# Transformer block: three attention branches, gated mixing and feed-forward layer

A Trainium2 kernel in Tile, and a series of changes to it. Each change is traced through the code, then its result is given.

The kernel projects the normalised input into heads, spills them to DRAM, and runs three attention branches in turn before gating, mixing and the feed-forward layer. Large matrix products split each fp32 operand into a high and a low `F32R` part and sum the three leading products in PSUM. In branch A, `queries_keys` prepares `QS`, `KA` and `KB` for one head. Each of four `pair` steps then forms the scores of two query blocks, reduces them on VectorE, exponentiates on ScalarE, transposes on TensorE and multiplies by `vH` and `vL`. The next head's operands are traced at pair `A_PRE`, and slots of each tag go to tiles in the order of their first writes, with data dependencies ordering the engines.

## The inputs

The reference program's inputs, by name, type and shape:

~~~text
x: float32 [1, 1024, 1024]
mem: float32 [1, 256, 1024]
norm_mix: float32 [1, 1024]
w_in: float32 [1, 1024, 6656]
w_gate: float32 [1, 1024, 3072]
b_gate: float32 [1, 3072]
a_q_norm: float32 [1, 64]
a_k_norm: float32 [1, 64]
a_lambda_q1: float32 [1, 64]
a_lambda_k1: float32 [1, 64]
a_lambda_q2: float32 [1, 64]
a_lambda_k2: float32 [1, 64]
a_subln: float32 [1, 128]
b_q_norm: float32 [1, 128]
b_k_norm: float32 [1, 128]
mem_norm: float32 [1, 1024]
w_mem_kv: float32 [1, 1024, 1024]
c_q_norm: float32 [1, 128]
c_k_norm: float32 [1, 128]
w_branch: float32 [1, 3, 512, 1024]
w_out: float32 [1, 1024, 1024]
norm_ffn: float32 [1, 1024]
w_ffn_gate: float32 [1, 1024, 2816]
w_ffn_up: float32 [1, 1024, 2816]
w_ffn_down: float32 [1, 2816, 1024]
~~~

## The kernel

This version passes the check below. Parts that the changes do not touch are left out, as marked.

~~~python
import math
from contextlib import ExitStack
import concourse.bass as bass
import concourse.tile as tile
from concourse import mybir
from concourse.masks import make_identity
from concourse._compat import with_exitstack
F32 = mybir.dt.float32
F32R = mybir.dt.float32r
F16 = mybir.dt.float16
I32 = mybir.dt.int32
AF = mybir.ActivationFunctionType
ALU = mybir.AluOpType
AX = mybir.AxisListType
PSUM = bass.MemoryType.PSUM
DRAM = bass.MemoryType.DRAM
P = 128
D = 1024
T = 1024
KT = D // P
NMEM = 256
AH = 4
BH = 4
DFF = 2816
NF = DFF // P
EPS = 1e-6
LAMBDA_INIT = 0.8 - 0.6
BIG = 1e30
XN = 6
NATB = 2
A_PRE = 1
G_C0, G_C, G_A0, G_A, G_B0, G_B = 1, 0.25, 4, 0.5, 13, 0.65
SLOPE_A = [2.0 ** (-8.0 * (i + 1) / AH) for i in range(AH)]
SLOPE_B = [2.0 ** (-8.0 * (i + 1) / 12) for i in range(12)]
UNITS = ([(h, 4 + h) for h in range(4)] + [(8, 9), (10, 11)] + [(12 + n, 24 + n) for n in range(12)]
         + [(36 + h, 40 + h) for h in range(4)] + [(44, 45), (46, 47)])
U_AQK, U_AV, U_BQK, U_BV = 0, 4, 6, 18
PK_NMIX, PK_NMEM, PK_NFFN, PK_BG = 0, 8, 16, 24
PK_AQ, PK_AK, PK_SUB, PK_BQ, PK_BK, PK_CQ, PK_CK = range(48, 55)
PK_LAM = 56
PK_COLS = PK_LAM + 4 * 64
@with_exitstack
def hybrid_block_kernel(ctx: ExitStack, tc: tile.TileContext, x, xT, mem, w_ab, w_cq, w_kv,
                        w_gate, w_br, w_out, w_fg, w_fu, w_fd, pk_d, strip_d, bias0_d, bias1_d, bias2_d, out):
    nc = tc.nc
    def pool(name, bufs=1, space=None, stack=ctx):
        kw = {} if space is None else {"space": space}
        return stack.enter_context(tc.tile_pool(name=name, bufs=bufs, **kw))
    def rsqrt(tp, val, mean, shape, tag):
        v, y, t = (tp.tile(shape, F32, name=m) for m in (tag + "v", tag + "y", tag + "t"))
        nc.vector.tensor_scalar(out=v, in0=val, scalar1=mean, scalar2=EPS, op0=ALU.mult, op1=ALU.add)
        nc.vector.tensor_scalar(out=t.bitcast(I32), in0=v.bitcast(I32), scalar1=1, scalar2=None,
                                op0=ALU.logical_shift_right)
        nc.vector.tensor_scalar(out=y.bitcast(I32), in0=t.bitcast(I32), scalar1=-1, scalar2=0x5F3759DF,
                                op0=ALU.mult, op1=ALU.add)
        for _ in range(3):
            nc.vector.tensor_mul(t, y, y)
            nc.vector.scalar_tensor_tensor(out=t, in0=t, scalar=-0.5, in1=v, op0=ALU.mult, op1=ALU.mult)
            nc.vector.scalar_tensor_tensor(out=y, in0=t, scalar=1.5, in1=y, op0=ALU.add, op1=ALU.mult)
        return y
    def rsqrt2(tp, val, n, shape, names):
        z, t = (tp.tile(shape, F32, name=m) for m in names)
        nc.scalar.activation(t, val, AF.Ln, bias=cst[:, {64: 0, 128: 1, D: 3}[n]:][:, :1])
        nc.scalar.activation(z, t, AF.Exp, bias=cst[:, 2:3], scale=-0.5)
        nc.vector.tensor_mul(t, z, z)
        nc.vector.scalar_tensor_tensor(out=t, in0=val, scalar=n * EPS, in1=t, op0=ALU.add, op1=ALU.mult)
        nc.vector.scalar_tensor_tensor(out=z, in0=t, scalar=1.5, in1=z, op0=ALU.subtract, op1=ALU.mult, reverse0=True)
        return z
    nc.scalar.preload_act_table_set("natural_log_exp_and_others")
    dram = pool("dram", space=DRAM)
    spill = [dram.tile([P, 4, T], F32, name=f"spill{b}") for b in range(3)]
    const = pool("const")
    ident = const.tile([P, P], F32, name="ident")
    make_identity(nc, ident)
    pk = const.tile([P, PK_COLS], F32, name="pk")
    nc.sync.dma_start(out=pk, in_=pk_d)
    cst = const.tile([P, 4], F32, name="cst")
    for i, v in enumerate((64 * EPS, 128 * EPS, -0.5 * math.log(2.0), D * EPS)):
        nc.vector.memset(cst[:, i:i + 1], v)
    ones = const.tile([P, P], F32, name="ones")
    nc.vector.memset(ones, 1.0)
    gk = const.tile([P, 4], F32, name="gk")
    for i, (a, b, dh) in enumerate(((PK_AQ, PK_AK, 64), (PK_BQ, PK_BK, 128), (PK_CQ, PK_CK, 128))):
        nc.vector.scalar_tensor_tensor(out=gk[:, i:i + 1], in0=pk[:, a:a + 1], scalar=-2.0 * float(dh) ** 0.5,
                                       in1=pk[:, b:b + 1], op0=ALU.mult, op1=ALU.mult)
    nc.vector.tensor_scalar(out=gk[:, 3:4], in0=pk[:, PK_SUB:PK_SUB + 1], scalar1=(1.0 - LAMBDA_INIT) * 16.0,
                            scalar2=None, op0=ALU.mult)
    lams = const.tile([P, 4], F32, name="lams")
    nlam = lams[:, 3:4]
    wp = pool("wp")
    mmp = pool("mmp", 2, PSUM)
    def load_pieces(src, nk, cols):
        kp = 512 // cols
        pieces = []
        for k0 in range(0, nk, 2 * kp):
            kn = min(2 * kp, nk - k0)
            raw = wp.tile([P, 1024], F32, name="raw", bufs=3)[:, :kn * cols]
            nc.sync.dma_start(out=raw.rearrange("p (a b) -> p a b", b=cols), in_=src[:, k0:k0 + kn])
            for k1 in range(0, kn, kp):
                w = min(kp, kn - k1) * cols
                r = raw[:, k1 * cols:k1 * cols + w]
                wh = wp.tile([P, 512], F32R, name="wh", bufs=8)[:, :w]
                wl = wp.tile([P, 512], F32R, name="wl", bufs=8)[:, :w]
                nc.scalar.copy(wh, r)
                nc.gpsimd.tensor_sub(wl, r, wh.bitcast(F32))
                pieces.append((wh, wl))
        def at(k):
            i = (k % kp) * cols
            return [t[:, i:i + cols] for t in pieces[k // kp]]
        return at
    big = pool("big", 16)
    hT = [[big.tile([P, 2, 512], F32R, name="t4") for _ in range(KT)] for _ in range(2)]
    att = ctx.enter_context(ExitStack())
    spp = pool("spp", 3, PSUM, att)
    tpp = pool("tpp", 2, PSUM, att)
    opp = pool("opp", 1, PSUM, att)
    small = pool("small", 3, stack=att)
    def ps_tile(pl, name):
        return pl.tile([P, 512], F32, name=name)
    def project(lhs, pair, w):
        ps = ps_tile(mmp, "mm").rearrange("p (a b) -> p a b", a=2)
        for i in range(2):
            cols = slice((2 * pair + i) * P, (2 * pair + i + 1) * P)
            for kt in range(KT):
                wh, wl = w(kt)
                aH, aL = (lhs[kt][:, s, cols] for s in range(2))
                nc.tensor.matmul(ps[:, i], lhsT=aH, rhs=wh, start=kt == 0, stop=False)
                nc.tensor.matmul(ps[:, i], lhsT=aH, rhs=wl, start=False, stop=False)
                nc.tensor.matmul(ps[:, i], lhsT=aL, rhs=wh, start=False, stop=kt == KT - 1)
        return ps
    def product(ps, w, nk, rhs):
        for k in range(nk):
            wh, wl = w(k)
            rh, rl = rhs(k)
            nc.tensor.matmul(ps, lhsT=wh, rhs=rh, start=k == 0, stop=False)
            nc.tensor.matmul(ps, lhsT=wh, rhs=rl, start=False, stop=False)
            nc.tensor.matmul(ps, lhsT=wl, rhs=rh, start=False, stop=k == nk - 1)
        return ps
    def h_at(c):
        return lambda k: (hT[c][k][:, 0], hT[c][k][:, 1])
    def norm_rows(nat, n, width):
        nat = nat[:, :n]
        seg = 256 // width
        ss = small.tile([P, 16], F32, name="ss")[:, :n * seg]
        for i in range(0, n, 2):
            sq = natp.tile([P, 2, 256], F32, name="sq", bufs=1)
            nc.scalar.activation(sq, nat[:, i:i + 2], AF.Square)
            nc.vector.reduce_sum(ss[:, i * seg:(i + 2) * seg], sq.rearrange("p a (s b) -> p (a s) b", b=width), axis=AX.X)
        rs = rsqrt2(small, ss, width, [P, n * seg], [f"n{n * seg}{m}" for m in "zw"])
        v = nat.rearrange("p a (s b) -> p (a s) b", b=width)
        nc.gpsimd.tensor_mul(v, v, rs[:, :, None].broadcast_to([P, n * seg, width]))
    def rows(n):
        return natp.tile([P, 4, 256], F32, name="nat")[:, :n]
    def store(d, c, nat):
        nc.sync.dma_start(out=d[c], in_=nat)
    def load_rows(pl, d, c):
        nat = pl.tile([P, 4, 256], F32, name="nat", bufs=NATB)
        nc.sync.dma_start(out=nat, in_=d[c])
        return nat
    def transposes(blocks):
        tp = ps_tile(tpp, "tp")
        for i, b in enumerate(blocks):
            nc.tensor.transpose(out=tp[:, i * P:(i + 1) * P], in_=b, identity=ident)
        return tp
    proj = [dram.tile([2, P, 4, 256], F32, name=f"proj{u}") for u in range(len(UNITS))]
    proj_c = [dram.tile([2, P, 4, 256], F32, name=f"projc{u}") for u in range(2)]
    h12 = [dram.tile([P, 2, 512], F32, name=f"h12_{k}") for k in range(4)]
    vd = [dram.tile([16, 64, P], F32, name=f"vd{h}") for h in range(BH)]
# ... lines 169 to 171 left out
    ckT = kvp.tile([P, 4, NMEM], F32, name="ckT")
    cV = kvp.tile([P, 2, 512], F32, name="cV")
# ... lines 174 to 180 left out
    with ExitStack() as pst:
        tq = pool("tq", 12, stack=pst)
        if True:
            mT = []
            for k in range(KT // 2):
                t = tq.tile([P, 2, 512], F32R, name="t4")
                mT += [t[:, :, :NMEM], t[:, :, NMEM:]]
            def norm_transpose(src, ntile, pkcol, dst, xp):
                xs, ss = [], small.tile([P, 4], F32, name="pss")
                for i in range(ntile):
                    t = xp.tile([P, D], F32, name="xn", bufs=XN)
# ... lines 192 to 229 left out
        for k in range(4):
            nc.sync.dma_start(out=h12[k], in_=hT[1][k].bitcast(F32))
            full = []
            for i in range(2):
                full.append(lp.tile([P, 2, 512], F32, name="rawp", bufs=3))
# ... lines 235 to 238 left out
            ta, tb = (lp.tile([P, 2, 512], F32, name="ws", bufs=3) for _ in range(2))
# ... lines 240 to 244 left out
            for i, t in enumerate((t1, t2_, t3, t4_)):
                d = (big if i == 0 else tq).tile([P, 2, 512], F32R, name="t4")
# ... lines 247 to 250 left out
        def bank():
            turn[0] += 1
            pl, name = ((mmp, "mm"), (spp, "sp"), (spp, "sp"), (mmp, "mm"), (spp, "sp"), (opp, "op"))[turn[0] % 6]
            return ps_tile(pl, name).rearrange("p (a b) -> p a b", a=2)
        def project2(u):
            raws = []
            for i in range(4):
                pl, name = ((wp, "raw"), (lp, "rawp"))[i % 2]
                r = pl.tile([P, 1024], F32, name=name, bufs=3)
# ... lines 260 to 263 left out
            def put(src):
                ps = []
                for k in range(2):
                    wh = wp.tile([P, 512], F32R, name="wh", bufs=8)
                    wl = wp.tile([P, 512], F32R, name="wl", bufs=8)
                    r = src[:, k * 512:(k + 1) * 512]
                    nc.scalar.copy(wh, r)
                    nc.gpsimd.tensor_sub(wl, r, wh.bitcast(F32))
                    ps.append((wh, wl))
                return lambda k: [t[:, (k % 2) * 256:(k % 2 + 1) * 256] for t in ps[k // 2]]
            def prod(w, op):
                for j in range(2):
                    ps = bank()
                    for i in range(2):
                        cols = slice((2 * j + i) * P, (2 * j + i + 1) * P)
                        for k in range(4):
                            wh, wl = w(k)
                            aH, aL = (hops[op][k][:, s, cols] for s in range(2))
                            nc.tensor.matmul(ps[:, i], lhsT=aH, rhs=wh, start=k == 0, stop=False)
                            nc.tensor.matmul(ps[:, i], lhsT=aH, rhs=wl, start=False, stop=False)
                            nc.tensor.matmul(ps[:, i], lhsT=aL, rhs=wh, start=False, stop=k == 3)
                    yield slice(2 * j, 2 * j + 2), ps
            s1, s2 = (lp.tile([P, 1024], F32, name="ws", bufs=3) for _ in range(2))
            us = [wp.tile([P, 2, 256], F32, name="eg", bufs=2), lp.tile([P, 2, 256], F32, name="pu", bufs=2)]
# ... lines 288 to 294 left out
            for j, ps in prod(put(a12), "21"):
                nc.vector.tensor_add(c11[:, j], ps, us[j.start // 2])
            yield 0, 0, c11
            w = put(s2)
            nc.vector.tensor_sub(s2, a12, s2)
# ... lines 300 to 305 left out
            for j, ps in prod(put(s1), "T1"):
                nc.vector.tensor_add(c12[:, j], ps, us[j.start // 2])
                nc.vector.tensor_add(c22[:, j], ps, c21[:, j])
            yield 1, 1, c22
            for j, ps in prod(put(s2), "22"):
                nc.vector.tensor_add(c12[:, j], ps, c12[:, j])
            yield 0, 1, c12
            for j, ps in prod(put(a22), "T4"):
                nc.vector.tensor_sub(c21[:, j], c21[:, j], ps)
            yield 1, 0, c21
        for u in (U_AV, *range(U_AQK, U_AQK + 4, 2), *range(U_BV, U_BV + 6, 2), *range(U_BQK, U_BQK + 12, 2)):
            for i, c, nat in project2(u):
# ... lines 318 to 325 left out
        for k in range(4):
            hT[1][k] = big.tile([P, 2, 512], F32R, name="t4")
# ... lines 328 to 330 left out
    def early_gate(n):
        w = load_pieces(w_gate[n], KT, P)
        gates[n] = dram.tile([P, T], F32, name=f"gate{n}")
        for c in range(2):
            g = wp.tile([P, 512], F32, name="eg", bufs=2)
            nc.scalar.copy(g, product(ps_tile(mmp, "mm"), w, KT, h_at(c)))
            nc.sync.dma_start(out=gates[n][:, c * 512:(c + 1) * 512], in_=g)
    def some_gates(share, after=None):
        with ExitStack() as s_:
            if after is not None:
                s_.enter_context(tc.issue_after(after.ins))
            while gate_order and 24 - len(gate_order) < share:
                early_gate(gate_order.pop(0))
    with ExitStack() as st:
        cp = pool("cp", stack=st)
        some_gates(G_C0)
        for u in range(2):
            qT = [cp.tile([P, T], F32, name="cqT", bufs=4) for _ in range(2)]
# ... lines 349 to 353 left out
            for hh in range(2):
                h = 2 * u + hh
                for c in range(2):
                    pT = cp.tile([P, 2, 512], F32, name="cpT", bufs=2)
                    for i in range(4):
                        sp = ps_tile(spp, "sp")[:, :NMEM]
                        n = 4 * c + i
                        last = nc.tensor.matmul(sp, lhsT=qT[hh][:, n * P:(n + 1) * P], rhs=ckT[:, h], start=True, stop=True)
                        nm = small.tile([P, 2], F32, name="cnm")
                        nc.vector.tensor_reduce(out=nm[:, 0:1], in_=sp, op=ALU.min, axis=AX.X)
                        pr = cp.tile([P, NMEM], F32, name="cpr", bufs=3)
                        nc.scalar.activation(pr, sp, AF.Exp, bias=nm[:, 0:1], scale=-1.0, accum_out=nm[:, 1:2])
                        rl = small.tile([P, 1], F32, name="crl")
                        nc.vector.reciprocal(rl, nm[:, 1:2])
                        nc.vector.tensor_scalar(out=pr, in0=pr, scalar1=rl, scalar2=None, op0=ALU.mult)
                        tp = transposes([pr[:, k * P:(k + 1) * P] for k in range(2)])[:, :256]
                        nc.scalar.copy(pT[:, :, i * P:(i + 1) * P], tp.rearrange("p (a b) -> p a b", a=2))
                    op = ps_tile(opp, "op")
                    for k in range(2):
                        nc.tensor.matmul(op, lhsT=cV[:, k, h * P:(h + 1) * P], rhs=pT[:, k], start=k == 0, stop=k == 1)
                    oc = cp.tile([P, 512], F32, name="oc", bufs=2)
                    nc.vector.tensor_copy(oc, op)
                    nc.sync.dma_start(out=spill[2][:, h, c * 512:(c + 1) * 512], in_=oc)
                    some_gates(G_C0 + (2 * h + c + 1) * G_C, last)
    kst.close()
    with ExitStack() as st:
        ap = pool("ap", stack=st)
        some_gates(G_A0, last)
        def values(h):
            v = ap.tile([P, 4, 256], F32, name="nat", bufs=NATB).rearrange("p a b -> p (a b)").rearrange("p (k e) -> p k e", k=KT)
            for r2 in range(2):
                for s0 in range(2):
                    vs = proj[U_AV + h // 2].rearrange("c p (a b) e -> p c a b e", a=2)[64 * s0:64 * s0 + 64, :, r2, :,
                                                                                      (h % 2) * P:(h % 2 + 1) * P]
                    vd_ = v[64 * r2:64 * r2 + 64].rearrange("p (b t c) e -> p c t b e", b=2, t=2)[:, :, s0]
                    for r1 in range(2):
                        nc.sync.dma_start(out=vd_[:, r1], in_=vs[:, r1])
            vH = ap.tile([P, KT, P], F32R, name="vH")
            vL = ap.tile([P, KT, P], F32R, name="vL")
            nc.scalar.copy(vH, v)
            nc.gpsimd.tensor_sub(vL, v, vH.bitcast(F32))
            return vH, vL
        own = (slice(0, 64), slice(64, P))
        def queries_keys(h):
            strip = ap.tile([P, 27 * 64], F16, name="strip", bufs=2)
            nc.sync.dma_start(out=strip, in_=strip_d[h])
            nats = []
            QS = [ap.tile([P, T], F32R, name="qs", bufs=4) for c in range(2)]
            KA = [ap.tile([P, T], F32R, name="ka", bufs=4) for c in range(2)]
            KB = [ap.tile([P, T], F32R, name="kb", bufs=4) for c in range(2)]
            for c in range(2):
                nat = load_rows(ap, proj[U_AQK + h], c)
                nats.append(nat)
                tp = transposes([nat[:, i, 0:P] for i in range(4)])
                cs = slice(c * 512, (c + 1) * 512)
                for m in range(2):
                    nc.scalar.copy(QS[m][own[m], cs], tp[own[m]])
                    nc.vector.tensor_sub(QS[m][own[1 - m], cs], tp[own[m]], QS[m][own[m], cs].bitcast(F32))
            for hi in range(2):
                tp = ps_tile(tpp, "tp")
                tv = tp.rearrange("p (s r j) -> p s r j", s=2, r=4)
                for r in range(4):
                    nc.tensor.transpose(out=tv[:, :, r], in_=nats[r // 2][:, (2 * r + hi) % 4, P:2 * P], identity=ident)
                cs = slice(hi * 512, (hi + 1) * 512)
                for m in range(2):
                    g = gk[own[m], 0:1]
                    nc.scalar.activation(KA[m][own[m], cs], tp[own[m]], AF.Copy, scale=g)
                    nc.vector.scalar_tensor_tensor(out=KA[m][own[1 - m], cs], in0=tp[own[m]], scalar=g,
                                                   in1=KA[m][own[m], cs].bitcast(F32), op0=ALU.mult, op1=ALU.subtract)
                    for i in range(2):
                        nc.gpsimd.tensor_copy(KB[m][own[i], cs], KA[m][own[1 - i], cs].bitcast(F32))
            return strip, QS, KA, KB
        qk = queries_keys(0)
        for h in range(AH):
            strip, QS, KA, KB = qk
            vH, vL = values(h)
            for pair in range(4):
                if pair == A_PRE and h < AH - 1:
                    qk = queries_keys(h + 1)
                pts = [[ap.tile([P, 4, 256], F32R, name="pt", bufs=4) for _ in "HL"] for _ in range(2)]
                for e in range(2):
                    n = 2 * pair + e
                    off = (11 - (8 * (n % 2) + n // 2)) * 64
                    pr, lc = [], small.tile([P, 2], F32, name="alc")
                    for m in range(2):
                        tt = ap.tile([P, T], F32, name="s4", bufs=4)
                        nm = small.tile([P, 2], F32, name="anm")
                        for ch in range(2):
                            sp = ps_tile(spp, "sp")
                            cs = slice(ch * 512, (ch + 1) * 512)
                            nc.tensor.matmul(sp, lhsT=QS[m][:, n * P:(n + 1) * P], rhs=KA[m][:, cs], start=True, stop=False)
                            last = nc.tensor.matmul(sp, lhsT=QS[m][:, n * P:(n + 1) * P], rhs=KB[m][:, cs], start=False, stop=True)
                            nc.vector.tensor_tensor_reduce(
                                out=tt[:, cs], in0=sp, in1=strip[:, off + ch * 512:off + (ch + 1) * 512],
                                op0=ALU.add, op1=ALU.min, scale=1.0,
                                scalar=BIG if ch == 0 else nm[:, 0:1], accum_out=nm[:, ch:ch + 1])
                        nc.scalar.activation(tt, tt, AF.Exp, bias=nm[:, 1:2], scale=-1.0, accum_out=lc[:, m:m + 1])
                        pr.append(tt)
                    rl = small.tile([P, 2], F32, name="arl")
                    nc.vector.reciprocal(rl, lc)
                    nc.vector.tensor_mul(rl[:, 1:2], rl[:, 1:2], nlam)
                    nc.gpsimd.tensor_mul(pr[1], pr[1], rl[:, 1:2].broadcast_to([P, T]))
                    nc.vector.scalar_tensor_tensor(out=pr[0], in0=pr[0], scalar=rl[:, 0:1], in1=pr[1],
                                                   op0=ALU.mult, op1=ALU.add)
                    for hf in range(2):
                        tp = ps_tile(tpp, "tp")
                        for k in range(4):
                            kk = hf * 4 + k
                            nc.tensor.transpose(out=tp[:, k * P:(k + 1) * P], in_=pr[0][:, kk * P:(kk + 1) * P], identity=ident)
                        tv = tp.rearrange("p (a b) -> p a b", a=4)
                        qs = slice(e * P, (e + 1) * P)
                        nc.scalar.copy(pts[hf][0][:, :, qs], tv)
                        nc.vector.tensor_sub(pts[hf][1][:, :, qs], tv, pts[hf][0][:, :, qs].bitcast(F32))
                op = ps_tile(opp, "op")[:, :256]
                for k in range(8):
                    vh, vl = vH[:, k], vL[:, k]
                    ph_, pl_ = (t[:, k % 4] for t in pts[k // 4])
                    nc.tensor.matmul(op, lhsT=vh, rhs=ph_, start=k == 0, stop=False)
                    nc.tensor.matmul(op, lhsT=vh, rhs=pl_, start=False, stop=False)
                    nc.tensor.matmul(op, lhsT=vl, rhs=ph_, start=False, stop=k == 7)
                u_ = ap.tile([P, 256], F32, name="au")
                sq = ap.tile([P, 256], F32, name="asq")
                nc.scalar.copy(u_, op)
                nc.scalar.activation(sq, op, AF.Square)
                ms_ = ps_tile(opp, "op")[:, :256]
                nc.tensor.matmul(ms_, lhsT=ones, rhs=sq, start=True, stop=True)
                y = rsqrt2(ap, ms_, P, [P, 256], ("subz", "asq"))
                nc.vector.scalar_tensor_tensor(out=u_, in0=u_, scalar=gk[:, 3:4], in1=y, op0=ALU.mult, op1=ALU.mult)
                nc.sync.dma_start(out=spill[0][:, h, pair * 256:(pair + 1) * 256], in_=u_)
                some_gates(G_A0 + (4 * h + pair + 1) * G_A, last)
    with ExitStack() as st:
        bp = pool("bp", stack=st)
        up = pool("up", stack=st)
        bias0 = bp.tile([P, 256], F32, name="bias0")
        bias1 = bp.tile([P, 512], F32, name="bias1")
        bias2 = bp.tile([P, 128], F32, name="bias2")
        for t, s in ((bias0, bias0_d), (bias1, bias1_d), (bias2, bias2_d)):
            nc.sync.dma_start(out=t, in_=s)
        biases = (bias0, bias1, bias2)
        some_gates(G_B0, last)
        def operands(h, g):
            slope = SLOPE_B[4 * g + h]
            bw = (256, 512, 128)[g]
            bias = bp.tile([P, 512], F32, name="bias", bufs=2)[:, :bw]
            nc.gpsimd.tensor_scalar(out=bias, in0=biases[g], scalar1=slope, scalar2=None, op0=ALU.mult)
            qT = bp.tile([P, T], F32, name="bqT", bufs=2)
            kT = bp.tile([P, T], F32, name="bkT", bufs=2)
            for c in range(2):
                cs = slice(c * 512, (c + 1) * 512)
                nat = load_rows(bp, proj[U_BQK + 4 * g + h], c)
                tp = transposes([nat[:, i, 0:P] for i in range(4)])
                if g == 0:
                    nc.scalar.copy(qT.rearrange("p (n r j) -> p r n j", n=8, r=16)[:, 8 * c:8 * c + 8],
                                   tp.rearrange("p (r n j) -> p r n j", r=8, n=8))
                else:
                    nc.scalar.copy(qT[:, cs], tp)
                tp = transposes([nat[:, i, P:2 * P] for i in range(4)])
                nc.scalar.activation(kT[:, cs], tp, AF.Copy, scale=gk[:, 1:2])
            if g == 0:
                vt = bp.tile([P, 9, P], F32, name="vc", bufs=2)
                nc.sync.dma_start(out=vt[0:64, 0], in_=vd[h][:, 0:4])
                for cc in range(1, 8):
                    nc.sync.dma_start(out=vt[:, cc], in_=vd[h][:, 8 * cc - 4:8 * cc + 4])
                nc.sync.dma_start(out=vt[0:64, 8], in_=vd[h][:, 60:64])
            else:
                vt = bp.tile([P, KT, P], F32, name="bvt", bufs=2)
                vu, vi = (U_BV + h, 1) if g == 1 else (U_BV + 4 + h // 2, h % 2)
                for c in range(2):
                    nc.sync.dma_start(out=vt[:, 4 * c:4 * c + 4], in_=proj[vu][c][:, :, vi * P:(vi + 1) * P])
            return bias, qT, kT, vt
        units = [(h, g) for h in range(BH) for g in range(3)]
        nxt = operands(*units[0])
        for h in range(BH):
            st_mc = bp.tile([P, 3, 2, 8], F32, name="mc", bufs=2)
            U = []
            for g in range(3):
# ... lines 530 to 532 left out
                u_ = up.tile([P, T], F32, name=f"u{g}", bufs=2)
                U.append(u_)
                nms, ls = st_mc[:, g, 0], st_mc[:, g, 1]
                if g == 0:
                    kv_ = kT.rearrange("p (r j) -> p r j", r=16)
                    b0 = bias.rearrange("p (r j) -> p r j", r=16)
                    for q4 in range(2):
                        op = ps_tile(opp, "op")
                        for i in range(4):
# ... lines 542 to 547 left out
                            tt = bp.tile([P, 256], F32, name="bt", bufs=3)[:, :16 * w]
# ... lines 549 to 551 left out
                            pr = bp.tile([P, 256], F32, name="bpr", bufs=3)
                            t3 = tt.rearrange("p (r j) -> p r j", r=16)
                            tp = ps_tile(tpp, "tp")
                            pT = bp.tile([P, 4, P], F32, name="bpT", bufs=3)
# ... lines 556 to 560 left out
                            else:
                                l2 = small.tile([P, 2], F32, name="bl2")
# ... lines 563 to 584 left out
                elif g == 1:
                    for q4 in range(2):
                        op = ps_tile(opp, "op")
                        for r2 in range(2):
                            r = 2 * q4 + r2
                            tp = ps_tile(tpp, "tp")
                            pT = bp.tile([P, 4, P], F32, name="bpT", bufs=3)
                            for hi in range(2):
# ... lines 593 to 596 left out
                                tt = bp.tile([P, 256], F32, name="bt", bufs=3)
# ... lines 598 to 600 left out
                                pr = bp.tile([P, 256], F32, name="bpr", bufs=3)
# ... lines 602 to 610 left out
                else:
                    for q4 in range(2):
                        op = ps_tile(opp, "op")
                        tp = ps_tile(tpp, "tp")
                        pT = bp.tile([P, 4, P], F32, name="bpT", bufs=3)
# ... lines 616 to 621 left out
                        for i in range(4):
                            n = 4 * q4 + i
                            ii = slice(i * P, (i + 1) * P)
                            tt = bp.tile([P, 256], F32, name="bt", bufs=3)[:, :P]
# ... lines 626 to 628 left out
                            pr = bp.tile([P, 256], F32, name="bpr", bufs=3)[:, :P]
                            nc.scalar.activation(pr, tt, AF.Exp, bias=nms[:, n:n + 1], scale=-1.0, accum_out=ls[:, n:n + 1])
                            nc.tensor.transpose(out=tp[:, ii], in_=pr, identity=ident)
                        nc.scalar.copy(pT.rearrange("p a b -> p (a b)"), tp)
                        for i in range(4):
                            ii = slice(i * P, (i + 1) * P)
                            nc.tensor.matmul(op[:, ii], lhsT=vt[:, 4 * q4 + i], rhs=pT[:, i], start=True, stop=True)
                        nc.vector.tensor_copy(u_[:, q4 * 512:(q4 + 1) * 512], op)
                some_gates(G_B0 + (3 * h + g + 1) * G_B, last)
            tp = ps_tile(tpp, "tp")[:48, :P]
            nc.tensor.transpose(out=tp, in_=st_mc.rearrange("p a b c -> p (a b c)"), identity=ident)
            mr = bp.tile([48, P], F32, name="mr", bufs=1)
            nc.vector.tensor_copy(mr, tp)
            md = dram.tile([3, 2, T], F32, name="md", bufs=2)
# ... lines 643 to 646 left out
            mm_ = bp.tile([P, 3, 2, 8], F32, name="mm_", bufs=1)
            nc.sync.dma_start(out=mm_, in_=md.rearrange("g q (p i) -> p g q i", i=8))
            mn = bp.tile([P, 2, 8], F32, name="mn", bufs=1)
            nc.vector.tensor_tensor(out=mn[:, 0], in0=mm_[:, 0, 0], in1=mm_[:, 1, 0], op=ALU.min)
            nc.vector.tensor_tensor(out=mn[:, 0], in0=mn[:, 0], in1=mm_[:, 2, 0], op=ALU.min)
            eg = bp.tile([P, 3, 8], F32, name="eg", bufs=1)
            el = bp.tile([P, 3, 8], F32, name="el", bufs=1)
            nc.vector.tensor_sub(eg, mm_[:, :, 0], mn[:, 0:1].broadcast_to([P, 3, 8]))
            nc.scalar.activation(eg, eg, AF.Exp, scale=-1.0)
            nc.vector.tensor_mul(el, eg, mm_[:, :, 1])
            nc.vector.tensor_add(mn[:, 0], el[:, 0], el[:, 1])
# ... lines 658 to 660 left out
            wd = dram.tile([3, T], F32, name="wd", bufs=2)
            nc.sync.dma_start(out=wd.rearrange("g (p i) -> p g i", i=8), in_=eg)
            W = up.tile([P, 3, T], F32, name="W", bufs=1)
            nc.sync.dma_start(out=W, in_=wd[None, :, :].broadcast_to([P, 3, T]))
            nc.gpsimd.tensor_mul(U[1], U[1], W[:, 1])
            nc.vector.tensor_mul(U[0], U[0], W[:, 0])
            nc.vector.tensor_mul(U[2], U[2], W[:, 2])
            nc.vector.tensor_add(U[0], U[0], U[2])
            nc.vector.tensor_add(U[0], U[0], U[1])
            nc.sync.dma_start(out=spill[1][:, h], in_=U[0])
        some_gates(24)
    att.close()
    pb = pool("pb", 6, PSUM)
    a4 = pool("a4", 18)
    ev = pool("ev")
    turn = [0]
    def bank():
        turn[0] += 1
        return ps_tile(mmp, "mm") if turn[0] % 4 == 0 else ps_tile(pb, "pb")
    def t4(pl, dt=F32R):
        return pl.tile([P, 2, 512], dt, name="t4")
    def t2(name, bufs=1):
        return ev.tile([P, 512], F32, name=name, bufs=bufs)
    def split(dst, src, eng):
        nc.scalar.copy(dst[:, 0], src)
        eng.tensor_sub(dst[:, 1], src, dst[:, 0].bitcast(F32))
    CS = [slice(c * 512, (c + 1) * 512) for c in range(2)]
    mix = []
    for b, pl in ((0, a4), (2, big), (1, a4)):
        oT = [[t4(pl) for _ in range(2)] for k in range(4)]
        for k in range(4):
            for c in range(2):
                o = t2("c", 5)
                nc.sync.dma_start(out=o, in_=spill[b][:, k, CS[c]])
                split(oT[k][c], o, nc.gpsimd if c else nc.vector)
        if not mix:
            mix = [t4(a4, F32) for d in range(KT)]
        for d in range(KT):
            n = b * KT + d
            wb = load_pieces(w_br[n], 4, P)
            for c in range(2):
# ... lines 702 to 705 left out
                if b == 0:
                    nc.vector.tensor_mul(mix[d][:, c], pr, gate)
                else:
                    nc.vector.tensor_mul(gate, pr, gate)
                    nc.vector.tensor_add(mix[d][:, c], mix[d][:, c], gate)
# ... lines 711 to 715 left out
    x1d = dram.tile([KT, P, T], F32, name="x1d")
    RIGHT = ("11", "21", "22", "T1", "T2", "T3", "T4")
    def right(pl, src, eng):
        t = t4(pl)
        split(t, src, eng)
        return t
    def sums(b11, b12, b21, b22):
        t1, t2_, t3, t4_ = (t2(f"s{i}") for i in range(4))
        nc.vector.tensor_sub(t1, b12, b11)
        nc.vector.tensor_sub(t3, b22, b12)
        nc.vector.tensor_sub(t2_, b22, t1)
        nc.vector.tensor_sub(t4_, t2_, b21)
        return t1, t2_, t3, t4_
# ... lines 729 to 758 left out
    def left(srcs, nk):
        n = nk * P
        raws = []
        for i in range(2):
            raw = wp.tile([P, 1024], F32, name="raw", bufs=3)[:, :2 * n].rearrange("p (a b) -> p a b", a=2)
# ... lines 764 to 767 left out
        def put(name, src):
            wh = wp.tile([P, 512], F32R, name="wh", bufs=8)[:, :n]
            wl = wp.tile([P, 512], F32R, name="wl", bufs=8)[:, :n]
            nc.scalar.copy(wh, src)
            nc.gpsimd.tensor_sub(wl, src, wh.bitcast(F32))
            ws[name] = lambda k: (wh[:, k * P:(k + 1) * P], wl[:, k * P:(k + 1) * P])
        def comb(x, y, op):
            t = ev.tile([P, 512], F32, name="ws", bufs=4)[:, :n]
            nc.vector.tensor_tensor(out=t, in0=x, in1=y, op=op)
            return t
# ... lines 778 to 784 left out
    def quad(ws, rs, nk):
        def pr(a, b):
            return product(bank(), ws[a], nk, lambda k: (rs[b][k][:, 0], rs[b][k][:, 1]))
        def add(x, y, name, bufs=1, op=ALU.add):
            t = t2(name, bufs)
            nc.vector.tensor_tensor(out=t, in0=x, in1=y, op=op)
            return t
# ... lines 792 to 803 left out
    HF = NF // 2
    actd = [dram.tile([P, T], F32, name=f"act{f}") for f in range(NF)]
    for f in range(HF):
        def load(w):
            return lambda i, dst: nc.sync.dma_start(out=dst.rearrange("p a (k m) -> p (a k) m", m=P), in_=w[f + i * HF])
# ... lines 809 to 823 left out
    for nf in (3, 3, 3, 2):
# ... lines 825 to 836 left out
        for d in range(4):
            def load(i, dst):
                for j in range(2):
                    nc.sync.dma_start(out=dst[:, j].rearrange("p (k m) -> p k m", m=P),
                                      in_=w_fd[d + 4 * i][:, j * HF + f0:j * HF + f0 + nf])
# ... lines 842 to 848 left out
_INS = ["x", "xT", "mem", "w_ab", "w_cq", "w_kv", "w_gate", "w_br", "w_out", "w_fg", "w_fu", "w_fd",
        "pk", "strip", "bias0", "bias1", "bias2"]
def _layout(inputs):
    import numpy as np
    i = {k: np.asarray(v) for k, v in inputs.items()}
    a = {}
    def tok(v):
        return v.reshape(64, 4, 4, -1).transpose(2, 1, 0, 3).reshape(T, -1)
# ... lines 857 to 859 left out
    def kblocks(w, cols):
        k, n = w.shape
        return w.reshape(k // P, P, n // cols, cols).transpose(2, 1, 0, 3)
    w = kblocks(i["w_in"][0], P)
    def pairs(ps):
        return np.stack([np.concatenate([w[c] for c in u], axis=-1) for u in ps])
    a["w_ab"] = pairs(UNITS)
    a["w_cq"] = kblocks(i["w_in"][0][:, 6144:], 256)
    a["w_kv"] = kblocks(i["w_mem_kv"][0], 256)
    a["w_gate"] = kblocks(i["w_gate"][0], P)
    a["w_br"] = np.concatenate([kblocks(i["w_branch"][0, b], P) for b in range(3)])
    a["w_out"] = kblocks(i["w_out"][0], P)
    a["w_fg"] = kblocks(i["w_ffn_gate"][0], P)
    a["w_fu"] = kblocks(i["w_ffn_up"][0], P)
    a["w_fd"] = kblocks(i["w_ffn_down"][0], P)
    def cols(v):
        return v.reshape(-1, P).T
    lam = np.concatenate([i[n][0] for n in ("a_lambda_q1", "a_lambda_k1", "a_lambda_q2", "a_lambda_k2")])
    a["pk"] = np.concatenate([
        cols(i["norm_mix"][0]), cols(i["mem_norm"][0]), cols(i["norm_ffn"][0]), cols(i["b_gate"][0]),
        np.tile(i["a_q_norm"][0], 2)[:, None], np.tile(i["a_k_norm"][0], 2)[:, None], cols(i["a_subln"][0]),
        cols(i["b_q_norm"][0]), cols(i["b_k_norm"][0]), cols(i["c_q_norm"][0]), cols(i["c_k_norm"][0]),
        np.zeros((P, 1), np.float32), np.broadcast_to(lam, (P, 256))], axis=1)
    p = np.arange(P)
    dist = np.abs(16 * (np.arange(64) - (p % 64)[:, None])[:, None, :] + (np.arange(27) - 11)[None, :, None]
                  - 4 * (p // 64)[:, None, None]).reshape(P, -1)
    a["strip"] = np.stack([dist * s for s in SLOPE_A]).astype(np.float16)
    def masked(dist, ok):
        return np.where(ok, dist, BIG).astype(np.float32)
    tq = 16 * (p % 8) + 4 * (p // 8 % 4) + p // 32
    c = np.arange(256)
    tk = 16 * (c % 16 - 4) + 4 * (c // 16 % 4) + c // 64
    d0 = np.abs(tq[:, None] - tk)
    a["bias0"] = masked(d0, d0 <= 64)
    uk = 4 * (c % 64) + c // 64
    d1 = np.abs(np.stack([uk[:P], uk[P:]], 1)[:, :, None] - uk)
    a["bias1"] = masked(4 * d1, d1 <= 64).reshape(P, 512)
    d2 = np.abs(p[:, None] % 64 - p % 64)
    a["bias2"] = masked(16 * d2, p[:, None] // 64 == p // 64)
    return {n: np.ascontiguousarray(a[n]) for n in _INS}
def kernel(**inputs):
    import concourse.bacc as bacc
# ... lines 902 to 904 left out
    args = [nc.dram_tensor(f"in_{n}", v.shape, mybir.dt.from_np(v.dtype), kind="ExternalInput").ap()
            for n, v in arrays.items()]
    args.append(nc.dram_tensor("out_0", (D, T), F32, kind="ExternalOutput").ap())
# ... lines 908 to 913 left out
~~~

## The check

Each version is built for the chip and then run in the instruction-level simulator with its race detector on. The run must end, and the outputs must be finite and agree with the reference within bounds. A version can fail by a data race (a PSUM bank conflict among them), a semaphore race, a deadlock, NaN or inf, wrong values, a read of memory that it has not written, or a refusal by the build. The simulator fills memory that was never written with NaN and refuses most reads of bytes that still belong to an earlier tile. Tile gives a tile its slot at its first write; tiles of one tag take their slots in the order in which the code first writes them, while other ready work may be reordered; a deadlock over slots is found when the kernel is built.

## Change 1, to the kernel above

~~~diff
--- before.py
+++ after.py
@@ -28,7 +28,9 @@
 BIG = 1e30
 XN = 6
 NATB = 2
-A_PRE = 1
+A_PRE = 3
+QSB = 3
+STB = 1
 G_C0, G_C, G_A0, G_A, G_B0, G_B = 1, 0.25, 4, 0.5, 13, 0.65
 SLOPE_A = [2.0 ** (-8.0 * (i + 1) / AH) for i in range(AH)]
 SLOPE_B = [2.0 ** (-8.0 * (i + 1) / 12) for i in range(12)]
@@ -58,6 +60,8 @@
             nc.vector.scalar_tensor_tensor(out=t, in0=t, scalar=-0.5, in1=v, op0=ALU.mult, op1=ALU.mult)
             nc.vector.scalar_tensor_tensor(out=y, in0=t, scalar=1.5, in1=y, op0=ALU.add, op1=ALU.mult)
         return y
+    def copy_r(dst, src):
+        nc.sync.dma_start(out=dst.bitcast(F32), in_=src.bitcast(F32))
     def rsqrt2(tp, val, n, shape, names):
         z, t = (tp.tile(shape, F32, name=m) for m in names)
         nc.scalar.activation(t, val, AF.Ln, bias=cst[:, {64: 0, 128: 1, D: 3}[n]:][:, :1])
@@ -393,35 +397,43 @@
             nc.scalar.copy(vH, v)
             nc.gpsimd.tensor_sub(vL, v, vH.bitcast(F32))
             return vH, vL
-        own = (slice(0, 64), slice(64, P))
         def queries_keys(h):
             strip = ap.tile([P, 27 * 64], F16, name="strip", bufs=2)
             nc.sync.dma_start(out=strip, in_=strip_d[h])
             nats = []
-            QS = [ap.tile([P, T], F32R, name="qs", bufs=4) for c in range(2)]
+            QS = [ap.tile([P, T], F32R, name="qs", bufs=QSB) for c in range(2)]
             KA = [ap.tile([P, T], F32R, name="ka", bufs=4) for c in range(2)]
             KB = [ap.tile([P, T], F32R, name="kb", bufs=4) for c in range(2)]
             for c in range(2):
                 nat = load_rows(ap, proj[U_AQK + h], c)
                 nats.append(nat)
                 tp = transposes([nat[:, i, 0:P] for i in range(4)])
+                qh = ap.tile([P, 512], F32R, name="sth", bufs=STB)
+                ql = ap.tile([P, 512], F32R, name="stl", bufs=STB)
+                nc.scalar.copy(qh, tp)
+                nc.vector.tensor_sub(ql, tp, qh.bitcast(F32))
                 cs = slice(c * 512, (c + 1) * 512)
                 for m in range(2):
-                    nc.scalar.copy(QS[m][own[m], cs], tp[own[m]])
-                    nc.vector.tensor_sub(QS[m][own[1 - m], cs], tp[own[m]], QS[m][own[m], cs].bitcast(F32))
+                    ms = slice(64 * m, 64 * m + 64)
+                    copy_r(QS[m][0:64, cs], qh[ms])
+                    copy_r(QS[m][64:128, cs], ql[ms])
             for hi in range(2):
                 tp = ps_tile(tpp, "tp")
                 tv = tp.rearrange("p (s r j) -> p s r j", s=2, r=4)
                 for r in range(4):
                     nc.tensor.transpose(out=tv[:, :, r], in_=nats[r // 2][:, (2 * r + hi) % 4, P:2 * P], identity=ident)
+                kh = ap.tile([P, 512], F32R, name="sth", bufs=STB)
+                kl = ap.tile([P, 512], F32R, name="stl", bufs=STB)
+                nc.scalar.activation(kh, tp, AF.Copy, scale=gk[:, 0:1])
+                nc.vector.scalar_tensor_tensor(out=kl, in0=tp, scalar=gk[:, 0:1], in1=kh.bitcast(F32),
+                                               op0=ALU.mult, op1=ALU.subtract)
                 cs = slice(hi * 512, (hi + 1) * 512)
                 for m in range(2):
-                    g = gk[own[m], 0:1]
-                    nc.scalar.activation(KA[m][own[m], cs], tp[own[m]], AF.Copy, scale=g)
-                    nc.vector.scalar_tensor_tensor(out=KA[m][own[1 - m], cs], in0=tp[own[m]], scalar=g,
-                                                   in1=KA[m][own[m], cs].bitcast(F32), op0=ALU.mult, op1=ALU.subtract)
-                    for i in range(2):
-                        nc.gpsimd.tensor_copy(KB[m][own[i], cs], KA[m][own[1 - i], cs].bitcast(F32))
+                    ms = slice(64 * m, 64 * m + 64)
+                    copy_r(KA[m][0:64, cs], kh[ms])
+                    copy_r(KA[m][64:128, cs], kl[ms])
+                    copy_r(KB[m][0:64, cs], kl[ms])
+                    copy_r(KB[m][64:128, cs], kh[ms])
             return strip, QS, KA, KB
         qk = queries_keys(0)
         for h in range(AH):
@@ -445,7 +457,7 @@
                             last = nc.tensor.matmul(sp, lhsT=QS[m][:, n * P:(n + 1) * P], rhs=KB[m][:, cs], start=False, stop=True)
                             nc.vector.tensor_tensor_reduce(
                                 out=tt[:, cs], in0=sp, in1=strip[:, off + ch * 512:off + (ch + 1) * 512],
-                                op0=ALU.add, op1=ALU.min, scale=1.0,
+                                op0=ALU.add, op1=ALU.min, scale=SLOPE_A[h],
                                 scalar=BIG if ch == 0 else nm[:, 0:1], accum_out=nm[:, ch:ch + 1])
                         nc.scalar.activation(tt, tt, AF.Exp, bias=nm[:, 1:2], scale=-1.0, accum_out=lc[:, m:m + 1])
                         pr.append(tt)
~~~

The change fills `QS`, `KA` and `KB` by DMA from one-slot staging tiles, cuts `qs` to three slots, moves the next head's `queries_keys` to pair 3, and passes `scale=SLOPE_A[h]` to the score reduction. Two things are to be checked: whether head `h`'s `QS[0]` can be released while head `h + 1` waits for it, and whether `scale` agrees with the factors already in `gk` and `strip`.

Head `h` holds two of three `qs` slots; head `h + 1`'s `QS[0]` takes the third and its `QS[1]` waits for head `h`'s `QS[0]`. That tile is last read at pair 3, `e = 1`, `m = 0`. Pair 3 writes four `s4` tiles into four slots, and pair 2's transposes, which free the older ones, use `tp` tiles first written before those of `queries_keys(h + 1)`. The score matmuls therefore need nothing from head `h + 1`, and the slot comes back.

`gk[:, 0:1]` is built from `-2.0 * float(dh) ** 0.5` and the norm weights, with no slope. `_layout` stores `dist * s for s in SLOPE_A`, so `strip` already carries one slope, and `sp` plus `strip` is the complete negated score. The reduction now multiplies that by `SLOPE_A[h]`: 1/4, 1/16, 1/64 and 1/256 for the four heads.

The row minimum in `nm` shrinks with it, so `AF.Exp` stays finite, but the softmax is far too flat. Dividing by `lc` cannot undo a factor inside the exponent. `spill[0]` gets wrong values for every head.

Verdict: it gives wrong values.

Result: the version gave wrong values.

~~~text
output 0 (1, 1024, 1024): relative error 6.993e-01 (under 2e-2 is asked for); farthest at (0, 680, 1016): -36.11554718017578 for 11.628900527954102
~~~

## Change 2, to the kernel above

~~~diff
--- before.py
+++ after.py
@@ -28,7 +28,7 @@
 BIG = 1e30
 XN = 6
 NATB = 2
-A_PRE = 1
+A_PRE = 3
 G_C0, G_C, G_A0, G_A, G_B0, G_B = 1, 0.25, 4, 0.5, 13, 0.65
 SLOPE_A = [2.0 ** (-8.0 * (i + 1) / AH) for i in range(AH)]
 SLOPE_B = [2.0 ** (-8.0 * (i + 1) / 12) for i in range(12)]
@@ -58,6 +58,8 @@
             nc.vector.scalar_tensor_tensor(out=t, in0=t, scalar=-0.5, in1=v, op0=ALU.mult, op1=ALU.mult)
             nc.vector.scalar_tensor_tensor(out=y, in0=t, scalar=1.5, in1=y, op0=ALU.add, op1=ALU.mult)
         return y
+    def copy_r(dst, src):
+        nc.sync.dma_start(out=dst.bitcast(F32), in_=src.bitcast(F32))
     def rsqrt2(tp, val, n, shape, names):
         z, t = (tp.tile(shape, F32, name=m) for m in names)
         nc.scalar.activation(t, val, AF.Ln, bias=cst[:, {64: 0, 128: 1, D: 3}[n]:][:, :1])
@@ -393,35 +395,43 @@
             nc.scalar.copy(vH, v)
             nc.gpsimd.tensor_sub(vL, v, vH.bitcast(F32))
             return vH, vL
-        own = (slice(0, 64), slice(64, P))
         def queries_keys(h):
             strip = ap.tile([P, 27 * 64], F16, name="strip", bufs=2)
             nc.sync.dma_start(out=strip, in_=strip_d[h])
             nats = []
-            QS = [ap.tile([P, T], F32R, name="qs", bufs=4) for c in range(2)]
-            KA = [ap.tile([P, T], F32R, name="ka", bufs=4) for c in range(2)]
-            KB = [ap.tile([P, T], F32R, name="kb", bufs=4) for c in range(2)]
+            QS = [ap.tile([P, T], F32R, name="qs", bufs=3) for c in range(2)]
+            KA = [ap.tile([P, T], F32R, name="ka", bufs=3) for c in range(2)]
+            KB = [ap.tile([P, T], F32R, name="kb", bufs=3) for c in range(2)]
             for c in range(2):
                 nat = load_rows(ap, proj[U_AQK + h], c)
                 nats.append(nat)
                 tp = transposes([nat[:, i, 0:P] for i in range(4)])
+                qh = ap.tile([P, 512], F32R, name="sth", bufs=2)
+                ql = ap.tile([P, 512], F32R, name="stl", bufs=2)
+                nc.scalar.copy(qh, tp)
+                nc.vector.tensor_sub(ql, tp, qh.bitcast(F32))
                 cs = slice(c * 512, (c + 1) * 512)
                 for m in range(2):
-                    nc.scalar.copy(QS[m][own[m], cs], tp[own[m]])
-                    nc.vector.tensor_sub(QS[m][own[1 - m], cs], tp[own[m]], QS[m][own[m], cs].bitcast(F32))
+                    ms = slice(64 * m, 64 * m + 64)
+                    copy_r(QS[m][0:64, cs], qh[ms])
+                    copy_r(QS[m][64:128, cs], ql[ms])
             for hi in range(2):
                 tp = ps_tile(tpp, "tp")
                 tv = tp.rearrange("p (s r j) -> p s r j", s=2, r=4)
                 for r in range(4):
                     nc.tensor.transpose(out=tv[:, :, r], in_=nats[r // 2][:, (2 * r + hi) % 4, P:2 * P], identity=ident)
+                kh = ap.tile([P, 512], F32R, name="sth", bufs=2)
+                kl = ap.tile([P, 512], F32R, name="stl", bufs=2)
+                nc.scalar.activation(kh, tp, AF.Copy, scale=gk[:, 0:1])
+                nc.vector.scalar_tensor_tensor(out=kl, in0=tp, scalar=gk[:, 0:1], in1=kh.bitcast(F32),
+                                               op0=ALU.mult, op1=ALU.subtract)
                 cs = slice(hi * 512, (hi + 1) * 512)
                 for m in range(2):
-                    g = gk[own[m], 0:1]
-                    nc.scalar.activation(KA[m][own[m], cs], tp[own[m]], AF.Copy, scale=g)
-                    nc.vector.scalar_tensor_tensor(out=KA[m][own[1 - m], cs], in0=tp[own[m]], scalar=g,
-                                                   in1=KA[m][own[m], cs].bitcast(F32), op0=ALU.mult, op1=ALU.subtract)
-                    for i in range(2):
-                        nc.gpsimd.tensor_copy(KB[m][own[i], cs], KA[m][own[1 - i], cs].bitcast(F32))
+                    ms = slice(64 * m, 64 * m + 64)
+                    copy_r(KA[m][0:64, cs], kh[ms])
+                    copy_r(KA[m][64:128, cs], kl[ms])
+                    copy_r(KB[m][0:64, cs], kl[ms])
+                    copy_r(KB[m][64:128, cs], kh[ms])
             return strip, QS, KA, KB
         qk = queries_keys(0)
         for h in range(AH):
@@ -477,7 +487,7 @@
                 nc.scalar.activation(sq, op, AF.Square)
                 ms_ = ps_tile(opp, "op")[:, :256]
                 nc.tensor.matmul(ms_, lhsT=ones, rhs=sq, start=True, stop=True)
-                y = rsqrt2(ap, ms_, P, [P, 256], ("subz", "asq"))
+                y = rsqrt2(ap, ms_, P, [P, 256], ("subz", "subw"))
                 nc.vector.scalar_tensor_tensor(out=u_, in0=u_, scalar=gk[:, 3:4], in1=y, op0=ALU.mult, op1=ALU.mult)
                 nc.sync.dma_start(out=spill[0][:, h, pair * 256:(pair + 1) * 256], in_=u_)
                 some_gates(G_A0 + (4 * h + pair + 1) * G_A, last)
~~~

The change fills `QS`, `KA` and `KB` by DMA from two-slot `sth` and `stl` tiles, cuts their tags to three slots, sets `A_PRE` to 3, and renames a scratch tile `subw`. Two things are to be checked: whether pair 3's last reads of head `h`'s tiles can finish without waiting on head `h + 1`, and whether the stacked halves in `QS`, `KA` and `KB` still yield all the product terms.

Head `h` holds two of three slots in each of `qs`, `ka` and `kb`. Head `h + 1`'s index 0 tiles take the third, and its index 1 tiles wait for head `h`'s index 0 tiles, last read at pair 3, `e = 1`, `m = 0`. Those matmuls need `sp` slots, which the reductions free, and `s4` slots: pair 3 writes four tiles and there are four. Pair 2's transposes release the older `s4` tiles through `tp` tiles first written before head `h + 1`'s. So pair 3's scores finish unaided, the index 1 tiles are filled, `sth` and `stl` drain, and pair 3's own transposes follow. `subw` has one slot, freed when `rsqrt2` last reads it.

`QS[m]` holds `qh` on rows 0 to 63 and `ql` on rows 64 to 127. `KA[m]` holds `kh` over `kl`, `KB[m]` `kl` over `kh`. The first matmul sums qh·kh and ql·kl, the second adds qh·kl and ql·kh in the same `sp`. `gk[:, 0:1]` is applied before the rows move, so each row meets its own factor.

Verdict: it passes the check.

Result: the version passed the check.

## Change 3, on top of change 2

~~~diff
--- before.py
+++ after.py
@@ -473,7 +473,12 @@
                         tv = tp.rearrange("p (a b) -> p a b", a=4)
                         qs = slice(e * P, (e + 1) * P)
                         nc.scalar.copy(pts[hf][0][:, :, qs], tv)
-                        nc.vector.tensor_sub(pts[hf][1][:, :, qs], tv, pts[hf][0][:, :, qs].bitcast(F32))
+                        if hf:
+                            pf = ap.tile([P, 4, P], F32, name="pf", bufs=1)
+                            nc.scalar.copy(pf, tv)
+                            nc.gpsimd.tensor_sub(pts[hf][1][:, :, qs], pf, pts[hf][0][:, :, qs].bitcast(F32))
+                        else:
+                            nc.vector.tensor_sub(pts[hf][1][:, :, qs], tv, pts[hf][0][:, :, qs].bitcast(F32))
                 op = ps_tile(opp, "op")[:, :256]
                 for k in range(8):
                     vh, vl = vH[:, k], vL[:, k]
~~~

For the second half of the keys, the change copies the transposed probabilities from PSUM into a one-slot SBUF tile `pf` on ScalarE and forms the low part in `pts[hf][1]` on GpSimd instead of VectorE. Two things are to be checked: whether the single `pf` slot is released in time for each successive first write, and whether `pf` holds the same full-precision values that `tv` supplied to the subtraction.

Each pair first-writes `pf` twice, for `e = 0` and then `e = 1`, by `nc.scalar.copy(pf, tv)`; its only reader is the `nc.gpsimd.tensor_sub` on the next line. That subtraction needs `pts[1][0]`, copied just before, and a `pt` slot for `pts[1][1]`. There are four `pt` slots and four tiles per pair, so at `e = 0` it waits for the previous pair's `op` matmuls. Those rest on the previous pair's own subtractions, whose `pf` tiles came earlier in code order and are already released. No holder of `pf` waits on a later `pf`, and a `tp` tile kept by a waiting copy is read out once the older subtraction ends.

`pf` is `[P, 4, P]` in `F32`, the shape and dtype of `tv`, and the Trainium skill's page "ScalarE: Activation LUTs" gives that engine fp32 computation, so a plain copy keeps every value. The subtraction takes the same high part and writes the same `F32R` slice. Its inputs both lie in SBUF, as the page "PSUM — Partial Sum Buffer" demands of GpSimd.

Verdict: it passes the check.

Result: the version passed the check.
